# A change to a kernel

A Trainium2 kernel in raw Bass. Each change is traced through the code before it is run; then its result is given, and at the end why.

## The inputs

From the reference program:

~~~python
D_MODEL = 1024
BATCH = 1
SEQ = 256
DEPTH = 2
CHUNK = 64
D_MIX = 1024
RWKV_HEADS = 6
RWKV_HEAD_DIM = 64
RWKV_WIDTH = 384
DECAY_LORA = 64
ICLR_LORA = 64
GATE_LORA = 128
RWKV_IN = 1408
RWKV_GN_EPS = 64e-5
S5_GROUPS = 16
S5_GROUP_CH = 16
S5_WIDTH = 256
S5_STATE = 64
S5_MIN_STEP = 1e-3
S5_MAX_STEP = 1e-1
ATTN_HEADS = 6
ATTN_HEAD_DIM = 64
ATTN_WIDTH = 384
LEFT_CHUNKS = 8
BAND_CHUNKS = 9
BAND = 576
MAX_REL = 128
N_IN = 2816
D_FF = 2816
N_EXPERTS = 8
TOP_K = 2
N_DENSE_LAYERS = (DEPTH + 1) // 2
N_MOE_LAYERS = DEPTH // 2
RMS_EPS = 1e-6
kernel_name = 'hybrid_chunk_streaming_block'
~~~

The reference program's inputs, by name, type and shape:

~~~text
x: float32 [1, 256, 1024]
norm_mix_pre: float32 [2, 1024]
norm_mix_post: float32 [2, 1024]
norm_ffn_pre: float32 [2, 1024]
norm_ffn_post: float32 [2, 1024]
w_in: float32 [2, 1024, 2816]
w_out: float32 [2, 1024, 1024]
rwkv_mu: float32 [2, 1408]
rwkv_w0: float32 [2, 384]
rwkv_w_up: float32 [2, 64, 384]
rwkv_a0: float32 [2, 384]
rwkv_a_up: float32 [2, 64, 384]
rwkv_g_up: float32 [2, 128, 384]
rwkv_k_k: float32 [2, 384]
rwkv_k_a: float32 [2, 384]
rwkv_r_k: float32 [2, 6, 64]
rwkv_ln_w: float32 [2, 384]
rwkv_ln_b: float32 [2, 384]
s5_a_re: float32 [2, 16, 64]
s5_a_im: float32 [2, 16, 64]
s5_log_step: float32 [2, 16]
s5_b_re: float32 [2, 16, 64, 16]
s5_b_im: float32 [2, 16, 64, 16]
s5_c_re: float32 [2, 16, 16, 64]
s5_c_im: float32 [2, 16, 16, 64]
s5_d: float32 [2, 16, 16]
s5_w_glu: float32 [2, 256, 256]
s5_b_glu: float32 [2, 256]
s5_norm: float32 [2, 256]
attn_rel_bias: float32 [2, 6, 257]
attn_norm: float32 [2, 384]
ffn_w_gate: float32 [1, 1024, 2816]
ffn_w_up: float32 [1, 1024, 2816]
ffn_w_down: float32 [1, 2816, 1024]
moe_router: float32 [1, 1024, 8]
moe_w_gate: float32 [1, 8, 1024, 2816]
moe_w_up: float32 [1, 8, 1024, 2816]
moe_w_down: float32 [1, 8, 2816, 1024]
~~~

## The kernel

This version passes the check below. Parts that the changes do not touch are left out, as marked.

~~~python
from contextlib import ExitStack
import numpy as np
import concourse.bass as bass
from concourse import mybir
F32 = mybir.dt.float32
F32R = mybir.dt.float32r
ALU = mybir.AluOpType
ACT = mybir.ActivationFunctionType
AX = mybir.AxisListType
P = 128
D = 1024
S = 256
NT = S // P
KD = D // P
LAYERS = 2
EXPERTS = 8
MORE = 3
COLUMNS = EXPERTS + MORE + 1
F = 2816
FC = 256
CHUNKS = F // FC
WIN = 2816
WT = WIN // P
UNIT = 2048
UNITS = 7
USES = []
for _i in range(CHUNKS + 2):
    USES += [(_i, 0), (_i, 1)] if _i < CHUNKS else []
    USES += [(_i - 2, 2)] if _i >= 2 else []
NUSES = len(USES)
SPLIT_PLACE = [0, 1, 2, 3] * 3 + [0, 1, 2] * 3 + [0, 1, 2, 3] * 3
AHEAD = 3
assert NUSES == len(SPLIT_PLACE) == 33
EPS = 1e-6
GN_EPS = 64e-5
NEG_HALF_EXP = -0.6065306597126334
TWO_PI = 6.283185307179586
TWO_PI_HI = 6.28125
TWO_PI_LO = TWO_PI - TWO_PI_HI
ROUND = 12582912.0
GELU_C = 0.7978845608028654
COLS = {}
_at = 0
for _name, _n in [("mix_pre", 8), ("ffn_pre", 8), ("mu", 11), ("w0", 3), ("a0", 3), ("k_k", 3), ("k_a", 3),
                  ("r_k", 3), ("ln_w", 3), ("ln_b", 3), ("s5_d", 2), ("b_glu", 2), ("s5_norm", 2),
                  ("attn_norm", 3), ("a_re", 8), ("a_im", 8), ("log_step", 8)]:
    COLS[_name] = (_at, _n)
    _at += _n
NCOL = _at
LEVELS = 7
CONST = {}
_at = 0
for _name, _n in [("ident", 128), ("ones", 128), ("ones_head", 128), ("masks", 256), ("level", LEVELS * 128),
                  ("scan", 256), ("iota", 128)]:
    CONST[_name] = (_at, _n)
    _at += _n
NCONST = _at
def constants():
    i = np.arange(P)
    s, t = i[:, None], i[None, :]
    strict, incl = (s < t), (s <= t)
    level = [((s // (2 * m)) == (t // (2 * m))) & (s % (2 * m) < m) & (t % (2 * m) >= m)
             for m in (1 << np.arange(LEVELS))]
    scan = np.ones((P, S))
    scan[:, ::P] = 0
    parts = [np.eye(P), np.ones((P, P)), (s // 64) == (t // 64), strict, incl, *level, scan,
             np.broadcast_to(i, (P, P))]
    return np.concatenate([np.asarray(a, np.float32) for a in parts], axis=1)
ARENA = {}
def _place(start, items):
    at = start
    for name, n in items:
        ARENA[name] = (at, n)
        at += n
    return at
RING_END = UNITS * UNIT
_end = _place(RING_END, [
    ("x", NT * D), ("hT", KD * S), ("hn", NT * D), ("const", NCONST), ("cols", NCOL), ("b_blk", 512),
    ("c_blk", 512), ("w_glu", 512), ("lora", 384), ("g_up", 384), ("E", 4096), ("act", 1152),
    ("small", 320), ("router", 64)])
SCRATCH = _end
_end = _place(SCRATCH, [("kh", 768), ("bh", 768), ("pT", 11 * 257 + 1), ("pm", 2816), ("a", 768), ("lw", 768),
                        ("c", 768), ("qkT", 1536), ("vA", 768), ("bias", 2304), ("s", 1536),
                        ("PT", 1536), ("aO", 768)])
MIX_END = SCRATCH + 18432
assert _end <= MIX_END
ARENA_END = _place(MIX_END, [("natural", 2304), ("bonus", 768), ("g", 768)])
# ... lines 88 to 102 left out
SMALL = {}
# ... lines 104 to 112 left out
    def __init__(self):
        self.at = {}
        self.per = {}
        self.final = False
class Engine:
    def __init__(self, name, sems, steps):
        self.name, self.sems, self.steps = name, sems, steps
        self.count, self.part, self.i, self.start = 0, "before", None, 0
    def step(self, name=None):
        self.count += 1
        if name is not None:
            self.steps.at[name] = (self.name, self.count, self.part)
        return self.sems[self.name], 1
    def enter(self, i):
        self.part, self.i, self.start = "loop", i, self.count
    def leave(self, total):
        self.steps.per[self.name] = self.count - self.start
        self.part, self.i, self.count = "after", total, self.start
    def value(self, engine, value, part, back=0):
        if part != "before":
            value = value + self.steps.per.get(engine, 1) * (self.i - back)
        return self.sems[engine], value
    def last(self):
        part = self.part
        if part != "before" and self.count == self.start:
            part = "loop"
        return self.value(self.name, self.count, part)
    def at(self, name, back=0):
        if name not in self.steps.at and self.steps.final:
            raise KeyError(name)
        engine, value, part = self.steps.at.get(name, ("pe", 1 << 12, "before"))
        return self.value(engine, value, part, back)
def build(nc, steps, io):
    ctx = ExitStack()
    with ctx:
        arena = ctx.enter_context(nc.sbuf_tensor("arena", [P, SCRATCH], F32))
        with nc.sbuf_tensor("scratch", [P, ARENA_END - SCRATCH], F32) as scratch:
            pass
        split = ctx.enter_context(nc.sbuf_tensor("split", [P, 4, 2, UNIT], F32R))
        hTr = ctx.enter_context(nc.sbuf_tensor("hTr", [P, 2, KD, S], F32R))
        actTr = ctx.enter_context(nc.sbuf_tensor("actTr", [P, 2, 2, 2, P], F32R))
        ps = ctx.enter_context(nc.psum_tensor("ps", [P, 8, 512], F32))
        sems = {n: ctx.enter_context(nc.semaphore(f"{n}_done")) for n in ("pe", "act", "dve", "pool")}
        unit_filled = [ctx.enter_context(nc.semaphore(f"unit_filled{i}")) for i in range(UNITS)]
        x_loaded = ctx.enter_context(nc.semaphore("x_loaded"))
        const_loaded = ctx.enter_context(nc.semaphore("const_loaded"))
        params_loaded = ctx.enter_context(nc.semaphore("params_loaded"))
        bias_loaded = ctx.enter_context(nc.semaphore("bias_loaded"))
        gain_loaded = ctx.enter_context(nc.semaphore("gain_loaded"))
        router_loaded = ctx.enter_context(nc.semaphore("router_loaded"))
        out_stored = ctx.enter_context(nc.semaphore("out_stored"))
        def V(name, *dims):
            at, n = ARENA[name]
            size = int(np.prod(dims)) if dims else n
            a = arena[:, at:at + size] if at < SCRATCH else scratch[:, at - SCRATCH:at - SCRATCH + size]
            if len(dims) > 1:
                names = "abcd"[:len(dims)]
                a = a.rearrange(f"p ({' '.join(names)}) -> p {' '.join(names)}", **dict(zip(names, dims)))
            return a
        def C(name):
            at, n = CONST[name]
            return V("const")[:, at:at + n]
        def col(name, i=None):
            at, n = COLS[name]
            c = V("cols")
            return c[:, at:at + n] if i is None else c[:, at + i:at + i + 1]
        def sm(name, i=None, n=1):
            at, k = SMALL[name]
            s = V("small")
            return s[:, at:at + k] if i is None else s[:, at + i:at + i + n]
        def unit(i):
            return arena[:, i * UNIT:(i + 1) * UNIT]
        x, hT, hn = V("x", NT, D), V("hT", KD, S), V("hn", NT, D)
        ident, ones, ones_head = C("ident"), C("ones"), C("ones_head")
        E = V("E", 2, 8, S)
        pT, pm = V("pT", 11, 257), V("pm", 11, S)
        AR = V("AR", 3, NT, 2, P)
        kh, bh = V("kh", 3, S), V("bh", 3, S)
        natural = V("natural", 3, NT, 384)
        MAT = V("MAT", 12, 4, P)
        T, TT, Pm, Am = (V(n, 2, 6, P) for n in ("T", "TT", "Pm", "Am"))
        act_buf = V("act")[:, 0:1024].rearrange("p (a b) -> p a b", a=4)
        uT, qkT, vA = V("uT", 2, S), V("qkT", 6, S), V("vA", NT, 384)
        def bc(a, n):
            return a.unsqueeze(2).to_broadcast([P, a.shape[1], n])
        ffn_sum, hTe, y_sb = V("ffn_sum", NT, D), V("hTe", KD, P), V("y")
        disp, gated, gatedT = V("disp", NT, P), V("gated", NT, P), V("gatedT", NT, P)
        slot_of, gate_of = V("slot_of", NT, COLUMNS), V("gate_of", NT, COLUMNS)
        passes_at = ARENA["small"][0] + SMALL["passes"][0]
        passes = arena[0:1, passes_at:passes_at + 17].bitcast(mybir.dt.int32)
        block = ctx.enter_context(nc.Block())
        statics = []
        for L in range(LAYERS):
            statics += [("win", L, g) for g in range(WT // 2)] + [("wout", L, g) for g in range(KD // 2)]
            if L == 0:
                statics += [("ffn", 0, k) for k in range(NUSES)]
        assert len(statics) % UNITS == 0
        number = {u: k for k, u in enumerate(statics)}
        def place(kind, L, g):
            return number[(kind, L, g)] % UNITS
        def filled(kind, L, g):
            k = number[(kind, L, g)]
            return unit_filled[k % UNITS], 16 * (k // UNITS + 1)
        def filled_of_pass(k, i):
            per_pass = len(range(k % UNITS, NUSES, UNITS))
            return unit_filled[k % UNITS], 16 * (len(statics) // UNITS + k // UNITS + 1) + i * (16 * per_pass)
        def before(k, places):
            same = [q for q in range(NUSES) if places[q] == places[k]]
            earlier = [q for q in same if q < k]
            return (earlier[-1], 0) if earlier else (same[-1], 1)
        turn_before = {USES.index((max(j - 1, 0), 2)) if j else USES.index((2, 0)): j for j in range(CHUNKS)}
        LAST_GATE_UP = USES.index((CHUNKS - 1, 1))
        TURN_GATED, GATHER = 2, 8
        GATED_TURNED = USES.index((TURN_GATED + 1, 0))
        def split_last(k):
            return SPLIT_PLACE[(k + AHEAD) % NUSES] == SPLIT_PLACE[k]
        ring_place = [k % UNITS for k in range(NUSES)]
        @block.sync
        def _(sp):
            en = Engine("sp", sems, steps)
            sp.dma_start(V("x", NT, D), io["x"].rearrange("(n p) d -> p n d", p=P)).then_inc(x_loaded, 16)
            sp.dma_start(V("const"), io["const"]).then_inc(const_loaded, 16)
            def params(L):
                for k, name in enumerate(["cols", "b_blk", "c_blk", "w_glu", "lora", "g_up"]):
                    sp.dma_start(V(name), io[name][L]).then_inc(params_loaded, 16)
            params(0)
            sp.dma_start(V("router"), io["router"]).then_inc(router_loaded, 16)
            for k, (kind, L, g) in enumerate(statics):
                if (kind, L, g) == ("win", 1, 0):
                    sp.wait_ge(*en.at("0 ffn hT low 7"))
                    sp.wait_ge(*en.at("0 mix used params"))
                    params(1)
                if (kind, L, g) == ("ffn", 0, UNITS):
                    sp.wait_ge(*en.at("0 mix post gained"))
                    sp.dma_start(V("ffn_gain"), io["ffn_post"][0:1].to_broadcast([P, D])).then_inc(gain_loaded, 16)
                if k >= UNITS:
                    sp.wait_ge(*en.at("%s %d %d read" % statics[k - UNITS]))
                source = {"win": io["w_in"][L], "wout": io["w_out"][L], "ffn": io["ffn"]}[kind]
                sp.dma_start(unit(k % UNITS), source[g]).then_inc(unit_filled[k % UNITS], 16)
                if (kind, g) == ("wout", KD // 2 - 1):
                    sp.wait_ge(*en.at(f"{L} s5 scratch free"))
                    sp.dma_start(V("bias"), io["bias"][L]).then_inc(bias_loaded, 16)
                    sp.dma_start(V("mix_gain"), io["mix_post"][L:L + 1].to_broadcast([P, D])).then_inc(gain_loaded, 16)
            for k in range(UNITS):
                sp.wait_ge(*en.at("%s %d %d read" % statics[len(statics) - UNITS + k]))
                sp.dma_start(unit(k), io["moe"][k]).then_inc(unit_filled[k], 16)
            sp.wait_ge(*en.at("logits psum"))
            sp.dma_start(V("ffn_gain"), io["ffn_post"][1:2].to_broadcast([P, D])).then_inc(gain_loaded, 16)
            sp.wait_ge(*en.at("passes"))
            sp.wait_ge(*en.at(f"first split {AHEAD - 1}"))
            total = sp.value_load(passes[:, 16:17], min_val=EXPERTS, max_val=EXPERTS + MORE)
            def rest(expert):
                for k in range(UNITS, NUSES):
                    sp.wait_ge(*en.at(f"moe split {k - UNITS}", back=2 if k - UNITS < AHEAD else 1))
                    sp.dma_start(unit(k % UNITS), io["moe"][expert * NUSES + k]).then_inc(unit_filled[k % UNITS], 16)
            with sp.Fori(1, total) as i:
                en.enter(i)
                rest(sp.value_load(passes[:, bass.ds(i - 1, 1)], min_val=0, max_val=EXPERTS - 1))
                expert = sp.value_load(passes[:, bass.ds(i, 1)], min_val=0, max_val=EXPERTS - 1)
                for k in range(UNITS):
                    sp.wait_ge(*en.at(f"moe split {before(k, ring_place)[0]}", back=1))
                    sp.dma_start(unit(k), io["moe"][expert * NUSES + k]).then_inc(unit_filled[k], 16)
            en.leave(total)
            rest(sp.value_load(passes[:, bass.ds(total - 1, 1)], min_val=0, max_val=EXPERTS - 1))
            for k in range(AHEAD):
                sp.wait_ge(*en.at(f"moe split {before(k, ring_place)[0]}", back=1))
                sp.dma_start(unit(k)[:, 0:16], io["moe"][k][:, 0:16]).then_inc(unit_filled[k], 16)
            sp.wait_ge(*en.at("final"))
            sp.dma_start(io["out"].rearrange("(n p) d -> p n d", p=P), x).then_inc(out_stored, 16)
            sp.wait_ge(out_stored, 16)
        @block.tensor
        def _(t):
            pe = Engine("pe", sems, steps)
            def mm(out, lhsT, rhs, start=True, stop=True, **kw):
                return nc.tensor.matmul(out, lhsT, rhs, start=start, stop=stop, **kw)
            reader = {}
            def take(banks, by):
                for b in banks:
                    for r in reader.get(b, ()):
                        t.wait_ge(*pe.at(r))
                    reader[b] = (by,) if isinstance(by, str) else tuple(by)
            def hidden(L, which):
                for c in range(KD):
                    take([c], f"{L} {which} hT low {c}" if (L, which) == (0, "ffn") else f"{L} {which} hT {c}")
                    for n in range(NT):
                        t.wait_ge(*pe.at(f"{L} {which} hn {n}"))
                        last = nc.tensor.transpose(ps[:, c, n * P:(n + 1) * P], hn[:, n, c * P:(c + 1) * P], ident)
                    last.then_inc(*pe.step(f"{L} {which} hT psum {c}"))
            def ffn(tag, tiles, after=lambda i: None):
                parts, loop = CHUNKS * tiles, pe.part == "loop"
                k = 0
                def same(p):
                    return (p - 2, 0) if p >= 2 else (parts - 1 - (parts - 1 - p) % 2, 1)
                for i in range(CHUNKS + 2):
                    for half in range(2 if i < CHUNKS else 0):
                        t.wait_ge(*pe.at(f"{tag} split {k}", back=1 if loop and k < AHEAD else 0))
                        w = split[:, SPLIT_PLACE[k], :, :].rearrange("p a (c m) -> p a c m", c=4)
                        for n in range(tiles):
                            p = i * tiles + n
                            if half == 0 and (p >= 2 or loop):
                                q, back = same(p)
                                t.wait_ge(*pe.at(f"{tag} act {q}", back=back))
                            for c in range(4):
                                for a, b in ((0, 0), (0, 1), (1, 0)):
                                    last = mm(ps[:, p % 2, :], hTr[:, a, 4 * half + c, n * P:(n + 1) * P], w[:, b, c, :],
                                              start=(half == 0 and c == 0 and (a, b) == (0, 0)),
                                              stop=(half == 1 and c == 3 and (a, b) == (1, 0)), skip_group_check=True)
                            last.then_inc(*pe.step(f"{tag} gate_up {p}" if half else None))
                        steps.at[f"{tag} used {k}"] = ("pe", pe.count, pe.part)
                        k += 1
                    after(i)
                    for n in range(tiles if 1 <= i <= CHUNKS else 0):
                        p = (i - 1) * tiles + n
                        t.wait_ge(*pe.at(f"{tag} act {p}"))
                        if p >= 2 or loop:
                            q, back = same(p)
                            t.wait_ge(*pe.at(f"{tag} actT {q}", back=back))
                        for m in range(2):
                            last = nc.tensor.transpose(ps[:, 2 + p % 2, m * P:(m + 1) * P],
                                                       act_buf[:, p % 2, m * P:(m + 1) * P], ident)
                        last.then_inc(*pe.step(f"{tag} turned {p}"))
                    if i < 2:
                        continue
                    t.wait_ge(*pe.at(f"{tag} split {k}"))
                    w = split[:, SPLIT_PLACE[k], :, :].rearrange("p a (m d) -> p a m d", m=2)
                    if loop and i == 2:
                        t.wait_ge(*pe.at("moe summed 1"))
                    for n in range(tiles):
                        p = (i - 2) * tiles + n
                        t.wait_ge(*pe.at(f"{tag} actT {p}"))
                        for m in range(2):
                            for a, b in ((0, 0), (0, 1), (1, 0)):
                                for h in range(2):
                                    last = mm(ps[:, 4 + 2 * n + h, :], actTr[:, p % 2, a, m, :],
                                              w[:, b, m, h * 512:(h + 1) * 512],
                                              start=(i == 2 and m == 0 and (a, b) == (0, 0)),
                                              stop=(i == CHUNKS + 1 and m == 1 and (a, b) == (1, 0)),
                                              skip_group_check=True)
                        last.then_inc(*pe.step(f"{tag} down {p}"))
                    steps.at[f"{tag} used {k}"] = ("pe", pe.count, pe.part)
                    k += 1
            def gather(tag):
                for b in range(2):
                    for c in range(4 * b, 4 * b + 4):
                        for n in range(NT):
                            last = mm(ps[:, 6 + b, (c % 4) * P:(c % 4 + 1) * P], hn[:, n, c * P:(c + 1) * P],
                                      disp[:, n, :], start=(n == 0), stop=(n == NT - 1))
                    last.then_inc(*pe.step(f"{tag} gathered {b}"))
            def scatter(tag):
                t.wait_ge(*pe.at("moe y taken", back=1))
                t.wait_ge(*pe.at("moe hTe 1", back=1))
                for q in range(4):
                    n, h = q // 2, q % 2
                    mm(ps[:, 4 + q, :], gatedT[:, n, :], y_sb[:, h * 512:(h + 1) * 512]
                       ).then_inc(*pe.step(f"{tag} scattered {q}"))
            def experts():
                t.wait_ge(*pe.at("disp built"))
                gather("first")
                t.wait_ge(*pe.at("first hT low"))
                t.wait_ge(*pe.at(f"first split {AHEAD - 1}"))
                t.wait_ge(*pe.at("no outputs"))
                total = t.value_load(passes[:, 16:17], min_val=EXPERTS, max_val=EXPERTS + MORE)
                with t.Fori(0, total) as i:
                    pe.enter(i)
                    t.wait_ge(*pe.at("moe hT low", back=1))
                    def after(i):
                        if i == 0:
                            scatter("moe")
                        if i == TURN_GATED:
                            t.wait_ge(*pe.at("moe summed 3"))
                            for n in range(NT):
                                last = nc.tensor.transpose(ps[:, 6, n * P:(n + 1) * P], gated[:, n, :], ident)
                            last.then_inc(*pe.step("moe gated turned"))
                        if i == GATHER:
                            t.wait_ge(*pe.at("moe disp built"))
                            t.wait_ge(*pe.at("moe gatedT"))
                            gather("moe")
# ... lines 390 to 392 left out
            def win_tile(L, f):
                return unit(place("win", L, f // 2))[:, (f % 2) * D:(f % 2 + 1) * D].rearrange("p (c m) -> p c m", c=KD)
            t.wait_ge(const_loaded, 16)
            for L in range(LAYERS):
# ... lines 397 to 483 left out
                for n in range(NT):
# ... lines 485 to 494 left out
                    PT = V("PT", 3, 4, P)
# ... lines 496 to 543 left out
                def six(out_bank, lhs, rhs, step):
                    for h in range(6):
                        last = mm(ps[:, out_bank + h // 4, (h % 4) * P:(h % 4 + 1) * P], lhs(h), rhs(h),
                                  start=True, stop=True)
                    last.then_inc(*pe.step(step))
# ... lines 549 to 634 left out
                if L == 0:
                    t.wait_ge(*pe.at("0 ffn hT low 7"))
                    ffn("ffn", NT)
                    reader = {4: ("ffn y0 taken",), 5: ("ffn y0 taken",), 6: ("ffn y1 taken",), 7: ("ffn y1 taken",),
# ... lines 639 to 642 left out
                    take([0], "logits")
                    for n in range(NT):
                        for c in range(KD):
                            last = mm(ps[:, 0, n * 8:n * 8 + 8], hT[:, c, n * P:(n + 1) * P], router[:, c, :],
                                      start=(c == 0), stop=(c == KD - 1))
                    last.then_inc(*pe.step("logits psum"))
                    sel = V("sel", NT, EXPERTS)
                    earlier = C("masks")[:, 0:P]
                    take([1], "ranks")
                    t.wait_ge(*pe.at("sel"))
                    mm(ps[:, 1, 0:8], earlier, sel[:, 0, :])
                    mm(ps[:, 1, 8:16], earlier, sel[:, 1, :], stop=False)
                    mm(ps[:, 1, 8:16], ones, sel[:, 0, :], start=False)
                    mm(ps[:, 1, 16:24], ones, sel[:, 0, :], stop=False)
                    mm(ps[:, 1, 16:24], ones, sel[:, 1, :], start=False).then_inc(*pe.step("ranks psum"))
                    experts()
        @block.scalar
        def _(a):
            act = Engine("act", sems, steps)
            fn = nc.scalar.activation
            def rms(L, which):
                if L == 0 and which == "mix":
                    a.wait_ge(x_loaded, 16)
                for n in range(NT):
                    if not (L == 0 and which == "mix"):
                        a.wait_ge(*act.at(f"{L} x ready {which} {n}"))
                    a.wait_ge(*act.last())
                    fn(V("act")[:, 0:D], x[:, n, :], ACT.Square, accum_out=sm("ss", n)).then_inc(*act.step(f"{L} {which} ss {n}"))
                a.wait_ge(*act.at(f"{L} {which} ss mean"))
                a.wait_ge(*act.last())
                fn(sm("sq"), sm("v"), ACT.Sqrt).then_inc(*act.step(f"{L} {which} root"))
                for c in range(KD):
                    a.wait_ge(*act.at(f"{L} {which} hT psum {c}"))
                    a.wait_ge(*act.last())
                    fn(hTr[:, 0, c, :] if (L, which) == (0, "ffn") else hT[:, c, :], ps[:, c, 0:S], ACT.Copy,
                                scale=col("mix_pre" if which == "mix" else "ffn_pre", c)).then_inc(*act.step(f"{L} {which} hT {c}"))
            def high(tag, name, k, i=None):
                if tag == "moe":
                    if i is None:
                        a.wait_ge(*filled_of_pass(k, 0))
                    else:
                        a.wait_ge(*filled_of_pass(k, i))
                    source = unit(k % UNITS)
                else:
                    a.wait_ge(*filled("ffn", 0, k))
                    source = unit(place("ffn", 0, k))
                q, back = before(k, SPLIT_PLACE)
                if act.part == "loop" or back == 0:
                    a.wait_ge(*act.at(f"{tag} used {q}", back=back if k >= AHEAD else 0))
                fn(split[:, SPLIT_PLACE[k], 0, :], source, ACT.Copy).then_inc(
                    *act.step(f"{name} high {k}"))
            def ffn(tag, tiles, i=None):
                parts, loop = CHUNKS * tiles, act.part == "loop"
                def ahead(k):
                    u = k + AHEAD
                    if u < NUSES:
                        high(tag, tag, u, i)
                    elif loop:
                        high(tag, tag, u - NUSES, i + 1)
                if loop:
                    fn(sm("fr", 0, 1), sm("fr", 0, 1), ACT.Silu).then_inc(*act.step())
                for k in range(NUSES):
                    chunk, third = USES[k]
                    if not split_last(k):
                        ahead(k)
                    for n in range(tiles if third == 1 else 0):
                        p = chunk * tiles + n
                        a.wait_ge(*act.at(f"{tag} gate_up {p}"))
                        if p >= 2:
                            a.wait_ge(*act.at(f"{tag} act {p - 2}"))
                        elif loop:
                            a.wait_ge(*act.at(f"{tag} act {parts - 1}", back=1))
                        fn(act_buf[:, 2 + p % 2, :], ps[:, p % 2, 0:FC], ACT.Silu).then_inc(*act.step(f"{tag} silu {p}"))
                    for n in range(tiles if k in turn_before else 0):
                        p = turn_before[k] * tiles + n
                        a.wait_ge(*act.at(f"{tag} turned {p}"))
                        if p >= 2:
                            a.wait_ge(*act.at(f"{tag} down {p - 2}"))
                        elif loop:
                            a.wait_ge(*act.at(f"{tag} down {parts - 1}", back=1))
                        fn(actTr[:, p % 2, 0, :, :], ps[:, 2 + p % 2, 0:2 * P].rearrange("p (a b) -> p a b", a=2),
                           ACT.Copy).then_inc(*act.step(f"{tag} actT high {p}"))
                    if loop and k == GATED_TURNED:
                        a.wait_ge(*act.at("moe gated turned"))
                        a.wait_ge(*act.at("moe scattered 3"))
                        fn(gatedT, ps[:, 6, 0:2 * P].rearrange("p (a b) -> p a b", a=2), ACT.Copy
                           ).then_inc(*act.step("moe gatedT"))
                    if loop and k == LAST_GATE_UP + 1:
                        a.wait_ge(*act.at("moe hTe 1"))
                        a.wait_ge(*act.at(f"moe used {LAST_GATE_UP}"))
                        fn(hTr[:, 0, :, 0:P], hTe, ACT.Copy).then_inc(*act.step("moe hT high"))
                    if split_last(k):
                        ahead(k)
            for L in range(LAYERS):
                a.wait_ge(params_loaded, 96 * (L + 1))
                rms(L, "mix")
                a.wait_ge(*act.last())
                fn(sm("lr", 0, 8), col("log_step"), ACT.Exp).then_inc(*act.step(f"{L} step"))
                a.wait_ge(*act.at(f"{L} half angle"))
                a.wait_ge(*act.last())
                fn(sm("sn", 0, 8), sm("t1", 0, 8), ACT.Sin).then_inc(*act.step())
                a.wait_ge(*act.at(f"{L} half co-angle"))
                a.wait_ge(*act.last())
                fn(sm("cs", 0, 8), sm("t2", 0, 8), ACT.Sin).then_inc(*act.step(f"{L} sines"))
                a.wait_ge(*act.at(f"{L} log r"))
                a.wait_ge(*act.last())
                fn(sm("r", 0, 8), sm("r", 0, 8), ACT.Exp).then_inc(*act.step(f"{L} r"))
                for f in range(0, 19, 2):
                    a.wait_ge(*act.at(f"{L} proj psum {f}"))
                    dst = pT[:, f, 1:257] if f < 11 else uT[:, f - 11, :] if f < 13 else qkT[:, f - 13, :]
                    a.wait_ge(*act.last())
                    fn(dst, ps[:, f % 8, 0:S], ACT.Copy).then_inc(*act.step(f"{L} proj {f}"))
                a.wait_ge(*act.at(f"{L} vA psum 0"))
                a.wait_ge(*act.last())
                fn(vA[:, 0, :], ps[:, 3, 0:384], ACT.Copy).then_inc(*act.step(f"{L} vA 0"))
                a.wait_ge(*act.at(f"{L} shifted 9"))
                a.wait_ge(*act.last())
                fn(pm[0:64, 9, :], pm[0:64, 9, :], ACT.Tanh).then_inc(*act.step(f"{L} w_lo tanh"))
                a.wait_ge(*act.at(f"{L} shifted 10"))
                a.wait_ge(*act.last())
                fn(pm[:, 10, :], pm[:, 10, :], ACT.Tanh, scale=0.5).then_inc(*act.step(f"{L} g_lo tanh"))
                a.wait_ge(*act.at(f"{L} halved"))
                for q in range(3):
                    a.wait_ge(*act.at(f"{L} decay psum {q}"))
                    a.wait_ge(*act.last())
                    fn(V("lw", 3, S)[:, q, :], ps[:, q, 0:S], ACT.Tanh, scale=0.5, bias=sm("half", q)).then_inc(*act.step(f"{L} decay {q}"))
                for q in range(3):
                    a.wait_ge(*act.at(f"{L} rate psum {q}"))
                    a.wait_ge(*act.last())
                    fn(V("a", 3, S)[:, q, :], ps[:, 3 + q, 0:S], ACT.Tanh, scale=0.5, bias=sm("half", 3 + q)).then_inc(*act.step(f"{L} rate {q}"))
                a.wait_ge(*act.at(f"{L} g psum"))
                a.wait_ge(*act.last())
                fn(V("g"), ps[:, 6:8, :].rearrange("p a b -> p (a b)")[:, 0:768], ACT.Copy).then_inc(*act.step(f"{L} g"))
                a.wait_ge(*act.at(f"{L} kk"))
                a.wait_ge(*act.last())
                fn(V("e2"), V("kkn"), ACT.Square).then_inc(*act.step(f"{L} kk squared"))
                a.wait_ge(*act.at(f"{L} kk sum out"))
                a.wait_ge(*act.last())
                fn(V("e2"), V("e2"), ACT.Sqrt).then_inc(*act.step(f"{L} kk root"))
                a.wait_ge(*act.at(f"{L} c centred"))
                a.wait_ge(*act.last())
                fn(V("e1"), V("c"), ACT.Exp).then_inc(*act.step(f"{L} grown"))
                a.wait_ge(*act.at(f"{L} r~"))
                a.wait_ge(*act.last())
                fn(V("e1"), V("lw"), ACT.Exp).then_inc(*act.step(f"{L} grown before"))
                a.wait_ge(*act.at(f"{L} b k"))
# ... lines 789 to 807 left out
                for n in range(NT):
                    keys = (n + 1) * P
                    sprob = V("s", 6, keys)
                    a.wait_ge(*act.at(f"{L} max {n}"))
                    for h in range(6):
                        a.wait_ge(*act.last())
                        fn(sprob[:, h, :], sprob[:, h, :], ACT.Exp, bias=sm("rmax", h),
                                    accum_out=sm("rsum", h)).then_inc(*act.step(f"{L} probs {n}" if h == 5 else None))
                    PT = V("PT", 3, 4, P)
                    for k, m in enumerate([6, 7, 0] if n else [6, 7]):
                        a.wait_ge(*act.at(f"{L} PT psum {n} {m}"))
                        w = 4 if n or k == 0 else 2
                        a.wait_ge(*act.last())
                        fn(PT[:, k, 0:w, :], ps[:, m, 0:w * P].rearrange("p (a b) -> p a b", a=w), ACT.Copy).then_inc(*act.step(f"{L} PT {n} {m}"))
# ... lines 822 to 864 left out
                a.wait_ge(*act.at(f"{L} mixing over"))
                for k in range(AHEAD):
                    high(("ffn", "moe")[L], ("ffn", "first")[L], k)
                for n in range(NT):
                    a.wait_ge(*act.at(f"{L} out psum {n}"))
# ... lines 870 to 878 left out
                else:
# ... lines 880 to 886 left out
                    a.wait_ge(*act.last())
                    fn(hTr[:, 0, :, 0:P], hTe, ACT.Copy).then_inc(*act.step("first hT high"))
                    a.wait_ge(*act.at("passes"))
                    total = a.value_load(passes[:, 16:17], min_val=EXPERTS, max_val=EXPERTS + MORE)
# ... lines 891 to 907 left out
        def _(v):
            dve = Engine("dve", sems, steps)
            ve = nc.vector
            def tt(out, a0, a1, op, step=None):
                v.wait_ge(*dve.last())
                ve.tensor_tensor(out, a0, a1, op).then_inc(*dve.step(step))
            def ts(out, a0, s1, s2, op0, op1=None, step=None):
                v.wait_ge(*dve.last())
                (ve.tensor_scalar(out, a0, s1, s2, op0, op1) if op1 is not None
                         else ve.tensor_scalar(out, a0, s1, None, op0)).then_inc(*dve.step(step))
            def stt(out, a0, s, a1, op0, op1, step=None):
                v.wait_ge(*dve.last())
                ve.scalar_tensor_tensor(out=out, in0=a0, scalar=s, in1=a1, op0=op0, op1=op1).then_inc(*dve.step(step))
            def rstd(L, what, ssname, rootname, width, n=None):
                for s in ssname:
                    v.wait_ge(*dve.at(s))
                s = (lambda k: sm(k)) if n is None else (lambda k: sm(k, n))
                ts(s("v"), s("ss"), 1.0 / width, EPS, ALU.mult, ALU.add, what)
                v.wait_ge(*dve.at(rootname))
                v.wait_ge(*dve.last())
                ve.reciprocal(s("rstd"), s("sq")).then_inc(*dve.step())
            def normed(L, which):
                rstd(L, f"{L} {which} ss mean", [f"{L} {which} ss {n}" for n in range(NT)], f"{L} {which} root", D)
                for n in range(NT):
                    ts(hn[:, n, :], x[:, n, :], sm("rstd", n), None, ALU.mult, None, f"{L} {which} hn {n}")
            def table(L):
                th, st, r = sm("theta", 0, 8), sm("lr", 0, 8), sm("r", 0, 8)
                sn, cs, t0, t1, t2 = (sm(k, 0, 8) for k in ("sn", "cs", "t0", "t1", "t2"))
                v.wait_ge(*dve.at(f"{L} step"))
                tt(th, col("a_im"), st, ALU.mult)
                ts(t0, th, 1.0 / TWO_PI, ROUND, ALU.mult, ALU.add)
                ts(t0, t0, ROUND, None, ALU.subtract)
                stt(th, t0, -TWO_PI_HI, th, ALU.mult, ALU.add)
                stt(th, t0, -TWO_PI_LO, th, ALU.mult, ALU.add)
                ts(t1, th, 0.5, None, ALU.mult, None, f"{L} half angle")
                ts(t2, t1, -1.0, None, ALU.mult)
                tt(t2, t1, t2, ALU.max)
                ts(t2, t2, -1.0, TWO_PI / 4, ALU.mult, ALU.add, f"{L} half co-angle")
                ts(t0, col("a_re"), -1e-4, None, ALU.min)
                tt(r, t0, st, ALU.mult, f"{L} log r")
                v.wait_ge(*dve.at(f"{L} sines"))
                tt(t1, sn, sn, ALU.mult)
                stt(sn, sn, 2.0, cs, ALU.mult, ALU.mult)
                ts(cs, t1, -2.0, 1.0, ALU.mult, ALU.add)
                v.wait_ge(*dve.at(f"{L} r"))
                are, aim, fr, fi, u0, u1 = t0, col("a_im"), sm("fr"), sm("fi"), sm("u0"), sm("u1")
                tt(u0, r, cs, ALU.mult)
                ts(u0, u0, 1.0, None, ALU.subtract)
                tt(u1, r, sn, ALU.mult)
                tt(fr, u0, are, ALU.mult)
                tt(t1, u1, aim, ALU.mult)
                tt(fr, fr, t1, ALU.add)
                tt(fi, u1, are, ALU.mult)
                tt(t1, u0, aim, ALU.mult)
                tt(fi, fi, t1, ALU.subtract)
                tt(t1, are, are, ALU.mult)
                tt(t2, aim, aim, ALU.mult)
                tt(t1, t1, t2, ALU.add)
                v.wait_ge(*dve.last())
                ve.reciprocal(t1, t1).then_inc(*dve.step())
                tt(fr, fr, t1, ALU.mult)
                tt(fi, fi, t1, ALU.mult)
                cb = V("c_blk", 2, 8, 32)
                s0, s1, s2 = (V("natural")[:, k * 256:(k + 1) * 256].rearrange("p (a b) -> p a b", a=8)
                              for k in range(3))
                tt(s0, cb[:, 0], bc(fi, 32), ALU.mult)
                tt(s1, cb[:, 1], bc(fi, 32), ALU.mult)
                tt(s2, cb[:, 0], bc(fr, 32), ALU.mult)
                tt(cb[:, 0], s2, s1, ALU.subtract)
                tt(s1, cb[:, 1], bc(fr, 32), ALU.mult)
                stt(cb[:, 1], s1, -1.0, s0, ALU.mult, ALU.subtract, f"{L} c scaled")
            def low(tag, name, k):
                source = unit(place("ffn", 0, k) if tag == "ffn" else k % UNITS)
                v.wait_ge(*dve.at(f"{name} high {k}"))
                tt(split[:, SPLIT_PLACE[k], 1, :], source, split[:, SPLIT_PLACE[k], 0, :], ALU.subtract,
                   f"{name} split {k}")
                steps.at[f"{tag} 0 {k} read"] = ("dve", dve.count, dve.part)
            def ffn(tag, tiles, at_use):
                parts, loop = CHUNKS * tiles, dve.part == "loop"
                def ahead(k):
                    u = k + AHEAD
                    if u < NUSES or loop:
                        low(tag, tag, u % NUSES)
                for k in range(NUSES):
                    chunk, third = USES[k]
                    if not split_last(k):
                        ahead(k)
                    for n in range(tiles if third == 1 else 0):
                        p = chunk * tiles + n
                        v.wait_ge(*dve.at(f"{tag} silu {p}"))
                        if p >= 2:
                            v.wait_ge(*dve.at(f"{tag} turned {p - 2}"))
                        elif loop:
                            v.wait_ge(*dve.at(f"{tag} turned {parts - 1}", back=1))
                        tt(act_buf[:, p % 2, :], act_buf[:, 2 + p % 2, :], ps[:, p % 2, FC:2 * FC], ALU.mult,
                           f"{tag} act {p}")
                    for n in range(tiles if k in turn_before else 0):
                        p = turn_before[k] * tiles + n
                        v.wait_ge(*dve.at(f"{tag} actT high {p}"))
                        tt(actTr[:, p % 2, 1, :, :], ps[:, 2 + p % 2, 0:2 * P].rearrange("p (a b) -> p a b", a=2),
                           actTr[:, p % 2, 0, :, :], ALU.subtract, f"{tag} actT {p}")
                    at_use(k)
                    if split_last(k):
                        ahead(k)
            def dispatch(i, name):
                for n in range(NT):
                    at = slot_of[:, n, bass.ds(i, 1)] if dve.part == "loop" else slot_of[:, n, i:i + 1]
                    gate = gate_of[:, n, bass.ds(i, 1)] if dve.part == "loop" else gate_of[:, n, i:i + 1]
                    ts(disp[:, n, :], C("iota"), at, None, ALU.is_equal, None)
                    ts(gated[:, n, :], C("iota"), at, gate, ALU.is_equal, ALU.mult, name)
            def gathered(tag):
                for b in range(2):
                    v.wait_ge(*dve.at(f"{tag} gathered {b}"))
                    tt(hTe[:, 4 * b:4 * b + 4, :], ps[:, 6 + b, :].rearrange("p (c t) -> p c t", c=4),
                       bc(col("ffn_pre")[:, 4 * b:4 * b + 4], P), ALU.mult, f"{tag} hTe {b}")
            def route():
                v.wait_ge(*dve.at("logits psum"))
                lg, lg3 = sm("lg"), sm("lg").rearrange("p (n e) -> p n e", n=NT)
                v.wait_ge(*dve.last())
                ve.tensor_copy(lg, ps[:, 0, 0:16]).then_inc(*dve.step("logits"))
                for n in range(NT):
                    v.wait_ge(*dve.last())
                    ve.max(sm("m8", 8 * n, 8), sm("lg", 8 * n, 8)).then_inc(*dve.step())
                m8 = sm("m8").rearrange("p (n e) -> p n e", n=NT)
                second = m8[:, :, 1:2].to_broadcast([P, NT, EXPERTS])
                sel, eq, cum, prod = (V(k, NT, EXPERTS) for k in ("sel", "eq", "cum", "prod"))
                pick = V("pick")
                tt(sel, lg3, second, ALU.is_gt)
                tt(eq, lg3, second, ALU.is_equal)
                v.wait_ge(*dve.last())
                ve.tensor_reduce(pick, sel, AX.X, ALU.add).then_inc(*dve.step())
                for n in range(NT):
                    v.wait_ge(*dve.last())
                    ve.tensor_tensor_scan(cum[:, n, :], ones[:, 0:8], eq[:, n, :], 0.0, ALU.mult, ALU.add
                                          ).then_inc(*dve.step())
                tt(cum, cum, bc(pick, EXPERTS), ALU.add)
                stt(eq, cum, 2.0, eq, ALU.is_le, ALU.mult)
                tt(sel, sel, eq, ALU.add, "sel")
                tt(sm("g1"), m8[:, :, 1], m8[:, :, 0], ALU.subtract, "gate in")
                tt(lg3, lg3, m8[:, :, 0:1].to_broadcast([P, NT, EXPERTS]), ALU.subtract, "lg shifted")
                v.wait_ge(*dve.at("gate exp"))
                ts(sm("g1"), sm("g1"), 1.0, None, ALU.add)
                v.wait_ge(*dve.last())
                ve.reciprocal(sm("g1"), sm("g1")).then_inc(*dve.step())
                v.wait_ge(*dve.at("lg exp"))
                tt(lg3, lg3, bc(sm("g1"), EXPERTS), ALU.mult)
                tt(lg3, lg3, sel, ALU.mult)
                v.wait_ge(*dve.at("ranks psum"))
                v.wait_ge(*dve.last())
                ve.tensor_copy(V("rank"), ps[:, 1, 0:24]).then_inc(*dve.step("ranks"))
                rank, count = V("rank")[:, 0:16].rearrange("p (n e) -> p n e", n=NT), V("rank")[:, 16:24]
                v.wait_ge(*dve.last())
                ve.memset(V("slot_of"), -1.0).then_inc(*dve.step())
                v.wait_ge(*dve.last())
                ve.memset(V("gate_of"), 0.0).then_inc(*dve.step())
                stt(rank, rank, 1.0, sel, ALU.add, ALU.mult)
                ts(slot_of[:, :, 0:EXPERTS], rank, 1.0, None, ALU.subtract)
# ... lines 1065 to 1095 left out
            def hT_low(name):
                v.wait_ge(*dve.at(f"{name} hT high"))
                tt(hTr[:, 1, :, 0:P], hTe, hTr[:, 0, :, 0:P], ALU.subtract, f"{name} hT low")
            def summed(tag, which):
                for q in which:
                    n, h = q // 2, q % 2
                    v.wait_ge(*dve.at(f"{tag} scattered {q}"))
                    part = ffn_sum[:, n, h * 512:(h + 1) * 512]
                    tt(part, part, ps[:, 4 + q, :], ALU.add, f"{tag} summed {q}")
            def experts():
# ... lines 1106 to 1115 left out
                with v.Fori(0, total) as i:
                    dve.enter(i)
                    def at_use(k):
                        if 2 <= k < 6:
                            summed("moe", [k - 2])
                        if k == GATED_TURNED:
                            v.wait_ge(*dve.at("moe gated turned"))
                            dispatch(i + 1, "moe disp built")
                        if USES[k] == (GATHER - 2, 2):
                            gathered("moe")
                        if k == LAST_GATE_UP + 1:
                            hT_low("moe")
                    ffn("moe", 1, at_use)
                dve.leave(total)
                summed("last", range(4))
            for L in range(LAYERS):
# ... lines 1132 to 1159 left out
                v.wait_ge(*dve.at(f"{L} kk sum"))
                ts(flat["e2"], ps[:, 0:2, :].rearrange("p a b -> p (a b)")[:, 0:768], 1e-24, None, ALU.max, None,
                   f"{L} kk sum out")
                v.wait_ge(*dve.at(f"{L} kk root"))
# ... lines 1164 to 1252 left out
                for n in range(NT):
# ... lines 1254 to 1264 left out
                    v.wait_ge(*dve.last())
                    ve.tensor_reduce(sm("rmax", 0, 6), sprob, AX.X, ALU.max).then_inc(*dve.step())
                    ts(sm("rmax", 0, 6), sm("rmax", 0, 6), -1.0, None, ALU.mult, None, f"{L} max {n}")
                    v.wait_ge(*dve.at(f"{L} probs {n}"))
                    v.wait_ge(*dve.last())
# ... lines 1270 to 1329 left out
                steps.at[f"{L} mix used params"] = ("dve", dve.count, dve.part)
                for k in range(AHEAD):
                    low(("ffn", "moe")[L], ("ffn", "first")[L], k)
                rstd(L, f"{L} post ss mean", [f"{L} post square {n}" for n in range(NT)], f"{L} post root", D)
                v.wait_ge(gain_loaded, 16 + 32 * L)
# ... lines 1335 to 1343 left out
                if L == 0:
                    for c in range(KD):
                        v.wait_ge(*dve.at(f"0 ffn hT {c}"))
                        stt(hTr[:, 1, c, :], ps[:, c, 0:S], col("ffn_pre", c), hTr[:, 0, c, :], ALU.mult, ALU.subtract,
                            f"0 ffn hT low {c}")
                    ffn("ffn", NT, lambda k: None)
                    for n in range(NT):
# ... lines 1351 to 1367 left out
        def _(g):
            pool = Engine("pool", sems, steps)
            def tt(out, a0, a1, op, step=None):
                g.wait_ge(*pool.last())
                nc.gpsimd.tensor_tensor(out, a0, a1, op).then_inc(*pool.step(step))
            for L in range(LAYERS):
                g.wait_ge(*pool.at(f"{L} c scaled"))
                g.wait_ge(*pool.last())
                nc.gpsimd.memset(E[:, 0, :, 0:1], 1.0).then_inc(*pool.step())
                g.wait_ge(*pool.last())
                nc.gpsimd.memset(E[:, 1, :, 0:1], 0.0).then_inc(*pool.step())
                g.wait_ge(*pool.last())
                nc.gpsimd.tensor_copy(E[:, 0, :, 1], sm("cs", 0, 8)).then_inc(*pool.step())
                g.wait_ge(*pool.last())
                nc.gpsimd.tensor_copy(E[:, 1, :, 1], sm("sn", 0, 8)).then_inc(*pool.step(f"{L} E"))
                m = 2
                w0, w1 = V("natural")[:, 0:1016].rearrange("p (a b) -> p a b", a=8), \
                    V("natural")[:, 1024:2040].rearrange("p (a b) -> p a b", a=8)
                while m < S:
                    for first in (True, False):
                        a0, b0 = (slice(m - 1, m), 1) if first else (slice(1, m), m)
                        out = slice(m, m + 1) if first else slice(m + 1, 2 * m)
                        n = out.stop - out.start
                        br, bi = (E[:, q, :, b0:b0 + 1].to_broadcast([P, 8, n]) for q in range(2))
                        ar, ai = E[:, 0, :, a0], E[:, 1, :, a0]
                        o0, o1 = w0[:, :, 0:n], w1[:, :, 0:n]
                        tt(o0, ar, br, ALU.mult)
                        tt(o1, ai, bi, ALU.mult)
                        tt(E[:, 0, :, out], o0, o1, ALU.subtract)
                        tt(o0, ar, bi, ALU.mult)
                        tt(o1, ai, br, ALU.mult)
                        tt(E[:, 1, :, out], o0, o1, ALU.add, f"{L} E")
                    m *= 2
                for lv in range(1, LEVELS):
                    for n in range(NT):
                        g.wait_ge(*pool.at(f"{L} Pm psum {lv - 1} {n}"))
                        if lv == 1:
                            g.wait_ge(*pool.at(f"{L} T 0 {n}"))
                        level = C("level")[:, lv * P:(lv + 1) * P].unsqueeze(1).to_broadcast([P, 6, P])
                        tt(Am[:, n], MAT[:, n * 6:n * 6 + 6, 0, :], level, ALU.mult, f"{L} Am {lv} {n}")
def kernel(**inputs):
    import concourse.bacc as _bacc
    from concourse.bass_utils import run_bass_kernel_spmd as _run
    L = LAYERS
    i = {k: np.asarray(v) for k, v in inputs.items()}
    def tiles(a, n):
        return a.reshape(L, n, P).transpose(0, 2, 1)
    def groups(a):
        return a.reshape(L, 8, P).transpose(0, 2, 1)
    cols = np.concatenate([
        tiles(i["norm_mix_pre"], 8), tiles(i["norm_ffn_pre"], 8), tiles(i["rwkv_mu"], 11), tiles(i["rwkv_w0"], 3),
# ... lines 1419 to 1434 left out
    def ffn(gate, up, down):
        n = gate.shape[0]
        gu = np.stack([gate.reshape(n, KD, P, CHUNKS, FC), up.reshape(n, KD, P, CHUNKS, FC)], axis=4)
        gu = gu.transpose(0, 3, 2, 1, 4, 5).reshape(n, CHUNKS, P, KD * 512)
        dn = down.reshape(n, CHUNKS, 2, P, D).transpose(0, 1, 3, 2, 4).reshape(n, CHUNKS, P, 2 * D)
        chunks = np.concatenate([gu, dn], axis=3).reshape(n, CHUNKS, P, 3, UNIT).transpose(0, 1, 3, 2, 4)
        chunks = chunks.reshape(n, NUSES, P, UNIT)[:, [3 * c + third for c, third in USES]]
        return chunks.reshape(n * NUSES, P, UNIT)
    arrays = {
        "x": i["x"].reshape(S, D),
# ... lines 1445 to 1463 left out
    for _ in range(2):
        nc = _bacc.Bacc("TRN2", target_bir_lowering=False, num_devices=1)
        io = {k: nc.dram_tensor(f"in_{k}", a.shape, mybir.dt.from_np(a.dtype), kind="ExternalInput").ap()
              for k, a in arrays.items()}
        io["out"] = nc.dram_tensor("out_0", (S, D), F32, kind="ExternalOutput").ap()
        build(nc, steps, io)
        steps.final = True
    r = _run(nc, [{f"in_{k}": a for k, a in arrays.items()}], core_ids=[0])
    return r.results[0]["out_0"].reshape(1, S, D)
~~~

## The check

Each version is built for the chip and then run in the instruction-level simulator with its race detector on. The run must end, and the outputs must be finite and agree with the reference within bounds. A version can fail by a data race, a semaphore race, a deadlock, NaN or inf, wrong values, a read of memory that it has not written, or a refusal by the build. The simulator fills memory that was never written with NaN and refuses most reads of bytes that still belong to an earlier tile.

## Change 1, to the kernel above

~~~diff
--- before.py
+++ after.py
@@ -29,7 +29,7 @@
     USES += [(_i - 2, 2)] if _i >= 2 else []
 NUSES = len(USES)
 SPLIT_PLACE = [0, 1, 2, 3] * 3 + [0, 1, 2] * 3 + [0, 1, 2, 3] * 3
-AHEAD = 3
+AHEAD = 4
 assert NUSES == len(SPLIT_PLACE) == 33
 EPS = 1e-6
 GN_EPS = 64e-5
@@ -224,8 +224,11 @@
         LAST_GATE_UP = USES.index((CHUNKS - 1, 1))
         TURN_GATED, GATHER = 2, 8
         GATED_TURNED = USES.index((TURN_GATED + 1, 0))
-        def split_last(k):
-            return SPLIT_PLACE[(k + AHEAD) % NUSES] == SPLIT_PLACE[k]
+        splits_after = {k: [] for k in range(NUSES)}
+        for u in range(AHEAD, NUSES + AHEAD):
+            q = max(q for q in range(u) if (SPLIT_PLACE * 2)[q] == (SPLIT_PLACE * 2)[u])
+            q = max(q, u - AHEAD)
+            splits_after[q if q < LAST_GATE_UP else min(q + 1, NUSES - 1)].append(u)
         ring_place = [k % UNITS for k in range(NUSES)]
         @block.sync
         def _(sp):
@@ -693,18 +696,10 @@
                     *act.step(f"{name} high {k}"))
             def ffn(tag, tiles, i=None):
                 parts, loop = CHUNKS * tiles, act.part == "loop"
-                def ahead(k):
-                    u = k + AHEAD
-                    if u < NUSES:
-                        high(tag, tag, u, i)
-                    elif loop:
-                        high(tag, tag, u - NUSES, i + 1)
                 if loop:
                     fn(sm("fr", 0, 1), sm("fr", 0, 1), ACT.Silu).then_inc(*act.step())
                 for k in range(NUSES):
                     chunk, third = USES[k]
-                    if not split_last(k):
-                        ahead(k)
                     for n in range(tiles if third == 1 else 0):
                         p = chunk * tiles + n
                         a.wait_ge(*act.at(f"{tag} gate_up {p}"))
@@ -731,8 +726,11 @@
                         a.wait_ge(*act.at("moe hTe 1"))
                         a.wait_ge(*act.at(f"moe used {LAST_GATE_UP}"))
                         fn(hTr[:, 0, :, 0:P], hTe, ACT.Copy).then_inc(*act.step("moe hT high"))
-                    if split_last(k):
-                        ahead(k)
+                    for u in splits_after[k]:
+                        if u < NUSES:
+                            high(tag, tag, u, i)
+                        elif loop:
+                            high(tag, tag, u - NUSES, i + 1)
             for L in range(LAYERS):
                 a.wait_ge(params_loaded, 96 * (L + 1))
                 rms(L, "mix")
@@ -984,14 +982,8 @@
                 steps.at[f"{tag} 0 {k} read"] = ("dve", dve.count, dve.part)
             def ffn(tag, tiles, at_use):
                 parts, loop = CHUNKS * tiles, dve.part == "loop"
-                def ahead(k):
-                    u = k + AHEAD
-                    if u < NUSES or loop:
-                        low(tag, tag, u % NUSES)
                 for k in range(NUSES):
                     chunk, third = USES[k]
-                    if not split_last(k):
-                        ahead(k)
                     for n in range(tiles if third == 1 else 0):
                         p = chunk * tiles + n
                         v.wait_ge(*dve.at(f"{tag} silu {p}"))
@@ -1007,8 +999,9 @@
                         tt(actTr[:, p % 2, 1, :, :], ps[:, 2 + p % 2, 0:2 * P].rearrange("p (a b) -> p a b", a=2),
                            actTr[:, p % 2, 0, :, :], ALU.subtract, f"{tag} actT {p}")
                     at_use(k)
-                    if split_last(k):
-                        ahead(k)
+                    for u in splits_after[k]:
+                        if u < NUSES or loop:
+                            low(tag, tag, u % NUSES)
             def dispatch(i, name):
                 for n in range(NT):
                     at = slot_of[:, n, bass.ds(i, 1)] if dve.part == "loop" else slot_of[:, n, i:i + 1]
~~~

### Trace

1. Hunks in order.
   - `AHEAD` goes 3 to 4. It feeds the first-split loops on ACT and DVE, `sp`'s `back=2`, its `first split {AHEAD - 1}` and dummy fills, and PE's `back=1` and pre-loop wait.
   - `split_last` becomes the table `splits_after`, indexed by use and built from `SPLIT_PLACE`.
   - ACT `ffn` drops `ahead(k)` from both positions and calls `high` for each `u` in `splits_after[k]`, at the end of use k.
   - DVE `ffn` does the same with `low`.
   - Touched: `split` places 0..3, the `arena` ring units, `unit_filled0..6`, and the engine counters. No PSUM bank moves.

2. Table by hand. USES gives 0..5 = gate/up of chunks 0..2, 6 = (0,2), 9 = (1,2), 12 = (2,2), 28 and 29 = (10,0) and (10,1), 30..32 = (8,2), (9,2), (10,2). `LAST_GATE_UP` is 29. Places: 0..11 cycle 0,1,2,3; 12..20 cycle 0,1,2; 21..32 cycle 0,1,2,3 (21 at 0, 24 at 3, 32 at 3). For u=4..14 the last user is u-4, so these land after 0..10. u=15 (place 0, last user 12) lands after 12, and 16..23 after 13..20. u=24 (place 3, last user 11) takes max(11, 20) = 20. u=25..32 land after 21..28. u=33 has q=29, moved to 30; u=34 goes to 31; u=35 (q=31) and u=36 (q=32) go to 32. Uses 11 and 29 carry none. All 33 values appear once in ascending order, identically on both engines, so per-pass step counts stay at 33 highs and 33 lows.

3. Does `high` wait for the right reader? `q, back = before(k, SPLIT_PLACE)` gives 29, 30, 31, 32 with back 1 for k=0..3. `back=back if k >= AHEAD else 0` now turns k=3 into this trip's `used 32`, and the call is made in this trip after use 32. For k=24 it waits `used 11`. The old low half was read by the same PE use, and `low` waits `high`. Every place is overwritten only after its reader completed.

4. Can ACT block itself by waiting `used k` at the end of use k?
   - Trip k=0: PE use 0 needs `moe hT low` and `moe split 0`, both back 1, and the act of the earlier trip. None is later ACT work.
   - k=4: PE needs split 4, issued at ACT use 0, and the act of chunk 1 or 0. That silu was at use 3 or 1.
   - k=6: PE first turns chunk 1, then waits `actT` of chunk 0, made at use 4. Its loop wait `moe summed 1` is DVE's `at_use(3)`.
   - After use 5, PE waits `moe summed 3`, done at DVE `at_use(5)`, before DVE's low 9.
   - k=9..31: `turned j` needs act j, from use (j,1), earlier in ACT order. With two tiles ACT also waits `down p-2`, part of the same use k, which needs only earlier `actT`.
   - k=32: PE needs split 32 (issued at 28) and actT of chunk 10 (made at 31).
   No wait points forward.

5. DVE order: act, actT, `at_use`, then low. `act p` waits `turned p-2`; with two tiles this is chunk i-1, turned by PE right after use (i,1), needing act i-1 and actT i-2, both earlier. At k=24 it waits `gathered`, whose PE inputs `moe disp built` and `moe gatedT` belong to use 7. At 30 ACT issues `hT high` before high 33, and DVE's `hT_low` precedes low 0. The suspicion of a cycle through these side jobs finds no edge.

6. Pass carry. PE waits `moe split k` with back 1 for k<4. The lows for next-pass k=0..3 come at uses 30, 31, 32, 32 of the trip before. On trip 0 the loop-relative value falls at or below the start count, but `first split 3` was waited before `Fori`. `first split 3` is a real name, since both first loops use `range(AHEAD)`.

7. Ring. `rest` fills k=7..32 and waits split k-7, with back 2 for 7..10. Split 3 of pass i-1 was made in trip i-2, so k=10 is now correctly back 2; k=11 waits split 4 at back 1. Refills of 0..6 wait splits 28, 29, 30, 31, 32, 26, 27. ACT first needs refill 0 at use 30, and split 28 is made at 24. Refill 3 needs split 31, made at 27, before high 36. No cycle.

8. Fill counts. Statics are 15+33+15 = 63, nine per unit. For k=3, `per_pass` is 5 (3, 10, 17, 24, 31). The last trip's high for k=3 waits 16*(9+1)+total*80, and the tail now sends a fourth dummy fill to unit 3 after split 31. The value is reached exactly; the unit's other columns hold old finite data and the result is unused.

9. First split 3 in layer 0. ffn 3 is static 18, filled after static 11 = `("wout",0,0)` is read; moe 3 likewise waits static 59 = `("wout",1,0)`. Splits 0..2 waited only for win units, so this is a new dependence: ACT after `mixing over` waits for PE to read wout before ACT serves `out psum`. A cycle would need PE's out projection to wait for a later ACT or DVE read. Two tiles of 1024 columns fit four of eight banks, but those PE lines are left out. Static 22, which waits `0 mix post gained`, comes after 18 in `sp`'s order and is not needed by the first four splits.

10. Overlay. `scratch` is released before `split` is allocated, so the two share bytes. Place 3 is scratch floats 12288..16383: in the printed placement lines, the tail of `bias` (11788..14091), `s` (14092..15627) and the start of `PT`. It is now written right after `mixing over` instead of at ffn use 0. Those three are attention buffers of the finished mix. `ffn_sum`, `y`, `hTe` and `ffn_gain` live through ffn, where place 3 was already in use, so they must lie elsewhere. `mix_gain` and the route temporaries have left-out positions. `ffn_gain` loading only after `0 mix post gained` hints at a location that the mix still uses, outside `split`. This stays unproven.

11. Skipped wait for layer 1's first high 3: `act.part` is "before" and back is 1, so no `used` wait. The layer-0 use 32 precedes the y reads and all of layer 1's mix. `mixing over` follows, which closes it.

12. Legality is unchanged: the same ACT copy and DVE subtract on the same shapes, with no growth in space.

13. Weighing: tables, counters and carry agree, and no printed line shows a fault. The riskiest new access is the early write of place 3 over `bias`/`s`/`PT`, covered by `a.wait_ge(*act.at(f"{L} mixing over"))`, with the wout dependence next. The forecast is a pass, with a residue of doubt for the left-out placement and out-projection lines.

Verdict before the run: it passes the check (chance of passing: 80 in 100).

### Result

The version passed the check.

## Why change 1 passed

A near version deadlocked:

~~~text
DeadlockException: Deadlock detected!
simulate(): machine quiescent with 9 timeline(s) still parked — deadlock:
  Core 0: DVE waits for ACT, ACT waits for SP, SP waits for DVE.
  The program has branches, so an instruction said to be still to come may never run.
  Core 0: DVE is stuck at I-6745 (EventSemaphore, just before kernel.py:910): act_done (Sem101) is 146 and must be >= 147. ACT I-5127 (Activation, kernel.py:694) would add 1, but comes 1 instruction after I-5126, where ACT is stuck; 232 more instructions would add to it.
[cut]
~~~

From that version to this one:

~~~diff
--- before.py
+++ after.py
@@ -228,4 +228,5 @@
         for u in range(AHEAD, NUSES + AHEAD):
             q = max(q for q in range(u) if (SPLIT_PLACE * 2)[q] == (SPLIT_PLACE * 2)[u])
+            q = max(q, u - AHEAD)
             splits_after[q if q < LAST_GATE_UP else min(q + 1, NUSES - 1)].append(u)
         ring_place = [k % UNITS for k in range(NUSES)]
~~~

The riskiest place is split 24. `SPLIT_PLACE` skips place 3 from use 12 to use 23, so the last user of that place before 24 is use 11. Without `q = max(q, u - AHEAD)`, 24 lands in `splits_after[11]`, ahead of 15, which lands in `splits_after[12]`. Only splits 0 to 14 have then been made.

ACT's `high` for 24 waits for its ring fill. `sp` loads in order, and within a pass, before each load from use 7 on, it waits for the read seven uses back. Fill 22 needs the read of 15, so `sp` stops there; fill 24 needs the read of 17. That read is DVE's `low`, queued behind low 24, which waits for high 24.

The message shows this ring: DVE waits for ACT, ACT for SP, SP for DVE. ACT sits one instruction before the Activation that DVE needs. The message does not name the split, but 24 is the only one that the differing line moves.

The added line gives max(11, 20) = 20, after split 17 (made after use 14) and right after 23. Splits then run in ascending order 4 to 36, each at most `AHEAD` = 4 uses early, inside the ring of seven units. The rule comes from the code: a split must not be queued ahead of a split whose read its own ring fill waits for, and ascending order, the order in which `sp` fills the ring, ensures this.

On a chip. No chip run of this version is shown, and a pass in the simulator leaves that open.

The trace in hindsight. The forecast was right. Step 2 decided it: the table recounts correctly, with u=24 at 20 and all 33 values ascending on both engines. Step 7 says "No cycle" after testing the early and wrapped refills (splits 28 to 32, 26, 27); it never set fill 24 against split 17, and step 2 did not say what max(11, 20) prevents, so the actual danger was closed only implicitly. Steps 9 and 10 rested on left-out out-projection and placement lines. The pass settles, for the simulator, that the earlier first split 3 neither closes a cycle with the `wout` reads nor overwrites live scratch data.

To carry over. When a prefetch is scheduled by when its destination place becomes free, check that its order still matches the in-order fills of the source ring: a place that stays idle for many uses can pull one item ahead of others whose reads its own fill needs.
